# A change to a kernel

A Trainium2 kernel in raw Bass. Each change is traced through the code before it is run; then its result is given, and at the end why.

## The inputs

From the reference program:

~~~python
D_MODEL = 2048
BATCH = 1
SEQ = 512
DEPTH = 1
GRID_W = 64
CTX_LEN = 256
EPS = 1e-6
N_MOD = 6
M_HEADS = 4
M_HEAD_DIM = 256
M_WIDTH = M_HEADS * M_HEAD_DIM
M_CHUNK = 64
M_GATES = 4 * M_HEADS
M_COLS = 4 * M_WIDTH + M_GATES
CV_WIDTH = D_MODEL - M_WIDTH
CV_KSIZE = 31
CV_COLS = 2 * CV_WIDTH
D_MIX = M_WIDTH + CV_WIDTH
N_COLS = M_COLS + CV_COLS
PEER_HEADS = 8
PEER_NKEYS = 128
PEER_EXPERTS = PEER_NKEYS * PEER_NKEYS
PEER_QDIM = 256
PEER_HALF = PEER_QDIM // 2
PEER_TOPK = 16
PEER_BLOCK = 128
kernel_name = 'hybrid_mlstm_conformer_peer_dit'
_drawn_inputs = setup_inputs
def setup_inputs(seed: int = 0) -> dict:
    key = jax.random.key(seed)
    ks = jax.random.split(key, 24)
    D = D_MODEL
    def nrm(k, shape, s):
        return jax.random.normal(k, shape, jnp.float32) * s
    gate_base = jnp.concatenate([jnp.zeros((M_HEADS,), jnp.float32), jnp.linspace(3.0, 6.0, M_HEADS, dtype=jnp.float32),
                                 jnp.zeros((M_HEADS,), jnp.float32), jnp.linspace(3.0, 6.0, M_HEADS, dtype=jnp.float32)])
    return {
        'x': nrm(ks[0], (BATCH, SEQ, D), 1.0),
        'c': nrm(ks[1], (BATCH, D), 1.0),
        'ctx': nrm(ks[2], (BATCH, CTX_LEN, D), 1.0),
        'c_ctx': nrm(ks[3], (D,), 1.0),
        'w_mod': nrm(ks[4], (DEPTH, D, N_MOD * D), 0.5 * D ** -0.5),
        'b_mod': nrm(ks[5], (DEPTH, N_MOD * D), 0.02),
        'g_mix': 1.0 + nrm(ks[6], (DEPTH, D), 0.02),
        'g_ffn': 1.0 + nrm(ks[7], (DEPTH, D), 0.02),
        'w_in': nrm(ks[8], (DEPTH, D, N_COLS), D ** -0.5),
        'b_gate': gate_base + nrm(ks[9], (DEPTH, M_GATES), 0.1),
        'g_mhn': 1.0 + nrm(ks[10], (DEPTH, M_WIDTH), 0.02),
        'conv_w': nrm(ks[11], (DEPTH, CV_KSIZE, CV_WIDTH), CV_KSIZE ** -0.5),
        'conv_b': nrm(ks[12], (DEPTH, CV_WIDTH), 0.02),
        'cn_g': 1.0 + nrm(ks[13], (DEPTH, CV_WIDTH), 0.02),
        'cn_b': nrm(ks[14], (DEPTH, CV_WIDTH), 0.02),
        'w_out': nrm(ks[15], (DEPTH, D_MIX, D), D_MIX ** -0.5),
        'w_query': nrm(ks[16], (DEPTH, D, PEER_HEADS * PEER_QDIM), D ** -0.5),
        'sub_keys': nrm(ks[17], (DEPTH, 2, PEER_NKEYS, PEER_HALF), PEER_HALF ** -0.5),
        'u_emb': nrm(ks[18], (DEPTH, PEER_EXPERTS, D), D ** -0.5),
        'v_emb': nrm(ks[19], (DEPTH, PEER_EXPERTS, D), 1.0),
        'g_final': 1.0 + nrm(ks[20], (D,), 0.02),
    }
def setup_inputs(seed=0):
    import zlib
    import numpy as np
    out = dict(_drawn_inputs(seed))
    spreads = {}
    factors = {'g_mix': 3.34,
     'g_mhn': 67.899,
     'conv_b': 4.159,
     'cn_g': 56.284,
     'cn_b': 60.404,
     'g_final': 23.435,
     'g_ffn': 11.752}
    for name, (base, spread) in spreads.items():
        noise = np.random.default_rng([zlib.crc32(name.encode()), seed]).standard_normal(out[name].shape)
        drawn = base * np.exp(spread * noise) if base else spread * noise
        out[name] = __import__('jax').numpy.asarray(drawn.astype(out[name].dtype))
    for name, factor in factors.items():
        out[name] = (out[name] * factor).astype(out[name].dtype)
    return out
~~~

## The kernel

This version passes the check below. Parts that the changes do not touch are left out, as marked.

~~~python
import concourse.bass as bass
from concourse import mybir
from contextlib import ExitStack
F32 = mybir.dt.float32
F32R = mybir.dt.float32r
BF16 = mybir.dt.bfloat16
U32 = mybir.dt.uint32
ALU = mybir.AluOpType
ACT = mybir.ActivationFunctionType
AX = mybir.AxisListType
P = 128
D = 2048
KT = D // P
T = 512
C = 256
L = T + C
LT, CT = T // P, C // P
NB = 512
QT = KT // 4
GRID_W, ROWS = 64, T // 64
# ... lines 21 to 23 left out
GATES = 4 * HEADS
GATE0 = 4 * MW
CONV0 = GATE0 + GATES
CW = D - MW
CTILES = CW // P
TAPS = 31
PADW = GRID_W + TAPS - 1
# ... lines 31 to 34 left out
U0 = 16
# ... lines 36 to 41 left out
GROUPS = NK // GROUP
PRE = 44
# ... lines 44 to 55 stand in the diff
    return 32 + WO_R + 4 * (b - PAIRED) + ROW_ORDER.index(q) + 1
BANK_ORDER = (0, 4, 1, 2, 5, 3)
CONV_TURN = 10
def hybrid_layer(nc, x, c, ctx_in, c_ctx, w_mod, b_mod, g_mix, g_ffn, w_in, w_gate, b_gate, g_mhn, conv_w, conv_b,
                 cn_g, cn_b, w_out, w_query, keys_t, u_t, u_rows, v_t, v_rows, g_final, out):
    mod_dram = nc.dram_tensor("mod_rows", [4 * D], F32)
# ... lines 62 to 69 left out
    with ExitStack() as ctx:
        def sem(name):
            return ctx.enter_context(nc.semaphore(name))
        def region(name, words, stack=ctx):
            return stack.enter_context(nc.sbuf_tensor(name, [P, words], F32))
        ident = region("ident", P)[:, :]
# ... lines 76 to 84 left out
        with ExitStack() as parts:
            ring_lo = region("ring_lo", 8192, parts)[:, :].rearrange("p (q w) -> p q w", q=4)
        R0 = region("ring", 8192)[:, :]
        with ExitStack() as mixer:
            low = region("low", 28696, mixer)
            top = region("top", 12312, mixer)
            conv_col = region("conv_col", CTILES * TAPS, mixer)[:, :]
            chan_col = region("chan_col", 32, mixer)[:, :]
            c_silu = region("c_silu", 32, mixer)[:, :]
            gate_w = region("gate_w", KT * GATES, mixer)[:, :]
# ... lines 95 to 98 left out
            row_place = region("m_rows", T, mixer)[:, :]
            col_place = region("gate_cols", 10 * 64, mixer)[:, :]
        with ExitStack() as heads:
            region("heads_low_place", 20504, heads)
            pick = region("pick", 8 * P, heads)[:, :].rearrange("p (r m) -> p r m", m=P)
# ... lines 104 to 109 stand in the diff
            w_hi = region("w_hi", 4096, project)[:, :].rearrange("p (s w) -> p s w", s=2)
        with ExitStack() as output:
            mix_place = region("mix_hi", 8192, output)[:, :]
            mix_hi = mix_place.rearrange("p (f t) -> p f t", t=T)
# ... lines 114 to 139 left out
        with ExitStack() as sweep:
            acc = region("acc", JD * D, sweep)[:, :].rearrange("p (j n) -> p j n", j=JD)
            region("rows_a_place", D, sweep)
# ... lines 143 to 145 left out
            x2_dense = region("x2_dense", JD * D, sweep)[:, :].rearrange("p (j n) -> p j n", j=JD)
            region("split_rows_place", 2048 + 8192 + 2096 + 2048, sweep)
# ... lines 148 to 162 stand in the diff
        xT = low[:, 12288:24576].rearrange("p (k t) -> p k t", t=L)
        UPW = ROWS * PADW
        u_pad = top[:, 0:4 * UPW].rearrange("p (c r w) -> p c r w", r=ROWS, w=PADW)
        row_buf_b = top[:, 3072:4096].rearrange("p (b n) -> p b n", b=2)
        spill = top[:, 0:3072]
        spill_q = top[:, 8216:10264].rearrange("p (m t) -> p m t", t=T)
# ... lines 169 to 224 left out
        bank = ctx.enter_context(nc.psum_tensor("bank", [P, 8, 512], F32))
        bank_rows = bank[:, 0:4, :].rearrange("p b n -> p (b n)")
        ssq, rms, rstd = stat[:, 0:6], stat[:, 6:12], stat[:, 12:18]
# ... lines 228 to 230 left out
        consts_made = sem("consts_made")
# ... lines 232 to 234 left out
        quarter_full = [sem(f"quarter_full{q}") for q in range(4)]
        quarter_used = sem("quarter_used")
        setup_cols = sem("setup_cols")
        csig_made = sem("csig_made")
        dve_a = sem("dve_a")
        crep_made = sem("crep_made")
        x_squared = sem("x_squared")
        modulated1 = sem("modulated1")
# ... lines 243 to 250 stand in the diff
        spill_stored = sem("spill_stored")
        ln_squared = sem("ln_squared")
# ... lines 253 to 272 left out
        mod_bank_free = sem("mod_bank_free")
        h_made = sem("h_made")
        tr_full = sem("tr_full")
        tr_free = sem("tr_free")
        set_free = sem("set_free")
# ... lines 278 to 298 left out
        row_copied = sem("row_copied")
        mod_summed = sem("mod_summed")
# ... lines 301 to 363 left out
        y_squared = sem("y_squared")
        y_made = sem("y_made")
# ... lines 366 to 383 stand in the diff
            def part(w, b, q):
                return w[b, q, :, :].rearrange("p (k n) -> p k n", n=NB)
# ... lines 386 to 393 stand in the diff
                    sp.wait_ge(quarter_used, rows_used_up(15, r - WO_R))
# ... lines 395 to 430 stand in the diff
            for r in range(4 * PAIRED + 6, WO_R):
                in_load(r)
            def row_load(b, q):
                if b > PAIRED:
                    sp.wait_ge(quarter_used, rows_used_up(b - 1, q))
                elif q < 3:
                    sp.wait_ge(quarter_used, weights_used(WO_R - 3 + q))
# ... lines 438 to 444 stand in the diff
            sp.wait_ge(spill_stored, 16 * 6)
            def qk_load(h):
# ... lines 447 to 530 left out
        def _(pool):
            nc.gpsimd.memset(ident, 0.0).then_inc(consts_made, 1)
            nc.gpsimd.memset(mask, 0.0).then_inc(consts_made, 1)
            nc.gpsimd.memset(mean_w, 1.0 / CW).then_inc(consts_made, 1)
            nc.gpsimd.memset(eps_col, EPS)
            nc.gpsimd.memset(one_col, 1.0)
            nc.gpsimd.iota(iota, pattern=[[1, P]], base=0, channel_multiplier=0,
                           allow_small_or_imprecise_dtypes=True).then_inc(consts_made, 1)
            pool.wait_ge(consts_made, 4)
            nc.gpsimd.affine_select(out=ident, in_=ident, compare_op=ALU.not_equal, fill=1.0, base=0,
                                    pattern=[[-1, P]], channel_multiplier=1).then_inc(consts_made, 1)
            nc.gpsimd.affine_select(out=mask[:, 0, :], in_=mask[:, 0, :], compare_op=ALU.is_ge, fill=BIG, base=0,
# ... lines 543 to 564 stand in the diff
                    for c in range(4):
                        glu_product(0, c, u_pad[:, c, :, TAPS // 2:TAPS // 2 + GRID_W])
                        if c % 2:
                            pool.wait_ge(glu_used, c + 1)
                            pool.sem_inc(glu_done, 1)
                if r == 20:
                    pool.wait_ge(set_free, 6)
                    pool.wait_ge(conv_step, 2 * TAPS)
# ... lines 573 to 657 left out
        def _(act):
# ... lines 659 to 662 left out
            act.dma_start(mix_rows[48:64, :], g_ffn[0, :].rearrange("(r n) -> r n", n=P)).then_inc(rows_loaded, 16)
# ... lines 664 to 666 left out
            act.dma_start(conv_rows, conv_w[0, :, :]).then_inc(rows_loaded, 16)
            act.sem_inc(set_free, 2)
            act.wait_ge(setup_cols, 1)
            nc.scalar.activation(c_sig, bank[:, 0, 0:32], ACT.Sigmoid).then_inc(csig_made, 1)
            act.wait_ge(consts_made, 7)
            def mean_square(i):
# ... lines 673 to 715 stand in the diff
            act.dma_start(keysT, keys_t[:, :, :]).then_inc(rows_loaded, 16)
            act.dma_start(gate_b, b_gate[0, :].unsqueeze(1)).then_inc(rows_loaded, 16)
            def take_rows(b):
# ... lines 719 to 721 left out
                nc.scalar.activation(row_acc[b % 4], bank[:, 3 + 4 * (b % 2), :], ACT.Copy).then_inc(row_taken, 1)
            def store_rows(g):
                act.wait_ge(row_meaned, g + 1)
                nc.scalar.activation(row_place, bank[:, 2 + 4 * g, :], ACT.Copy, scale=float(CW)).then_inc(mrow_made, 1)
# ... lines 726 to 739 left out
            def empty_set(j):
# ... lines 741 to 752 left out
                if j < 6:
                    nc.scalar.activation(buf, src, ACT.Copy, scale=HD ** -0.5).then_inc(set_free, 1)
                else:
                    nc.scalar.activation(buf, src, ACT.Sigmoid).then_inc(set_free, 1)
                act.wait_ge(set_free, 2 + j + 1)
                dst = q_dram if j < 6 else o_dram
                act.dma_start(dst[:, 4 * (j % 2):4 * (j % 2) + 4, :], buf).then_inc(spill_stored, 16)
# ... lines 760 to 768 stand in the diff
                        if j:
# ... lines 770 to 772 left out
            def empty_kv(n):
                spilled(4 + n)
                if n == 1:
                    act.wait_ge(conv_step, 8 * TAPS)
# ... lines 777 to 855 left out
            for h in range(HEADS):
# ... lines 857 to 862 left out
                for d in range(2):
# ... lines 864 to 867 left out
                    for s in range(6):
                        g = g_col[:, s, r:r + 1]
                        if s >= LT:
                            last = nc.scalar.activation(probT[:, d, s, :], bank[:, 2 + d, :], ACT.Exp, bias=g,
                                                        scale=-1.0)
                        else:
                            lo, hi = ((s + 1) * P, T) if d == 0 else (0, s * P)
                            if hi > lo:
                                nc.scalar.activation(probT[:, d, s, lo:hi], bank[:, 2 + d, lo:hi], ACT.Exp, bias=g,
                                                     scale=-1.0)
# ... lines 878 to 897 left out
            act.wait_ge(quarter_used, weights_used(WO_R))
            split_hi(act, WO_R + 2)
            for f in range(8):
                act.wait_ge(ht_mixed, f + 1)
                nc.scalar.activation(mix_hi[:, f, :].bitcast(F32R), oT[:, f, :], ACT.Copy).then_inc(ht_hi, 1)
            split_hi(act, WO_R + 3)
            def square2(j, b, step):
                n = 4 * b + j
                act.wait_ge(wo_step, step)
                if n:
# ... lines 908 to 914 stand in the diff
                    split_hi(act, r + 2)
                if r % 4 == 1 and r > WO_R + 4:
                    b = (r - WO_R) // 4 - 1
# ... lines 918 to 924 stand in the diff
            for j in range(LT):
                square2(j, 3, 24 + 2 * j + 2)
                act.wait_ge(x2_squared, 12 + j + 1)
                nc.scalar.activation(rms2[:, j:j + 1], hssq[:, 4 * j + 3:4 * j + 4], ACT.Sqrt, bias=ssq2[:, j:j + 1],
                                     scale=1.0 / D).then_inc(x2_rms, 1)
            def h2_part(k):
                act.wait_ge(tr2_full, k + 1)
                nc.scalar.activation(h2_hi[:, k, :, :].bitcast(F32R),
                                     bank[:, k % 4, :].rearrange("p (j t) -> p j t", j=LT), ACT.Identity,
                                     bias=h2_shift[:, k:k + 1], scale=h2_scale[:, k:k + 1]).then_inc(tr2_hi, 1)
# ... lines 935 to 937 left out
            def copy_scores(b):
# ... lines 939 to 942 left out
                for m in range(4):
                    last = nc.scalar.activation(score[:, :, 4 * b + m, :],
                                                bank[:, s + m, :].rearrange("p (j n) -> p j n", j=LT), ACT.Copy)
                last.then_inc(score_copied, 1)
            def copy_h2():
                act.wait_ge(score_copied, 4)
                nc.scalar.activation(bank_rows[:, D - P:D], iota, ACT.Copy).then_inc(h2s_made, 1)
                nc.scalar.activation(bank_rows[:, 0:D - P], h2_sparse[:, 0:D - P], ACT.Copy).then_inc(h2s_made, 1)
# ... lines 951 to 957 stand in the diff
                for h in range(2):
                    for k in (4 * r + 3 + 2 * h, 4 * r + 4 + 2 * h):
# ... lines 960 to 966 stand in the diff
                    if r == 3:
# ... lines 968 to 972 left out
            def store_neurons(n, s):
                act.wait_ge(gelu_made, n + 1)
                act.dma_start(neuron_dram[bass.ds(n, 1), :, :].rearrange("a p t -> p (a t)"), neuron_out[:, s, :])\
# ... lines 976 to 982 stand in the diff
            def neurons(unit, q, store=True, wait=True):
# ... lines 984 to 1063 left out
            for o in range(4 * JD):
# ... lines 1065 to 1068 left out
                nc.scalar.activation(square_s[:, D:D + NB], acc[:, j, q * NB:(q + 1) * NB], ACT.Square,
                                     accum_out=hssq[:, 4 * j + q:4 * j + q + 1]).then_inc(y_squared, 1)
# ... lines 1071 to 1076 left out
        def _(dve):
            dve.sem_inc(mod_bank_free, 2)
            dve.wait_ge(csig_made, 1)
            nc.vector.tensor_tensor(c_silu, bank[:, 0, 0:32], c_sig, ALU.mult).then_inc(dve_a, 1)
            dve.wait_ge(dve_a, 1)
            nc.vector.tensor_copy(c_rep.rearrange("p k (v r) -> p k v r", v=2),
                                  c_silu.rearrange("p (v k) -> p k v", v=2).unsqueeze(3)
                                  .to_broadcast([P, KT, 2, 16])).then_inc(crep_made, 1)
            for w in range(2):
                nc.vector.tensor_reduce(pick_col[:, w:w + 1], ident[:, 16 * w::32], AX.X, ALU.add)\
                    .then_inc(crep_made, 1)
# ... lines 1088 to 1128 stand in the diff
                if q == 0:
                    dve.wait_ge(set_free, b + 3)
                for kk in range(QT):
# ... lines 1132 to 1134 left out
                    if q == 0 and kk == 0:
                        nc.vector.tensor_scalar(rows, ring[:, 3, kk, :], factor, None, ALU.mult).then_inc(row_added, 1)
# ... lines 1137 to 1145 left out
            def conv_turn(n):
# ... lines 1147 to 1149 left out
                if t - 5 < 4 * PAIRED:
                    dve.wait_ge(whi_made, t + 1)
                    sum_rows(t - 5)
# ... lines 1153 to 1158 stand in the diff
                    for cc in range(2):
                        n = 2 * TAPS * pair + 2 * tap + cc
# ... lines 1161 to 1249 left out
            def head_square(h, j):
# ... lines 1251 to 1254 left out
                nc.vector.tensor_tensor_reduce(out=gate_w, in0=hs, in1=hs, scale=1.0, scalar=0.0,
                                               op0=ALU.mult, op1=ALU.add,
                                               accum_out=hssq[:, 4 * j + h:4 * j + h + 1])\
# ... lines 1258 to 1336 left out
            def add_out(b, j):
                part = x2[:, j, b * NB:(b + 1) * NB]
# ... lines 1339 to 1376 left out
            for k in range(KT):
                dve.wait_ge(tr2_hi, k + 1)
                part = bank[:, k % 4, :]
# ... lines 1380 to 1547 left out
            def flush(unit, j):
                src = full_bank(unit, j)
                part = acc[:, j, (unit % 4) * NB:(unit % 4 + 1) * NB]
# ... lines 1551 to 1555 left out
            def merge(unit, j):
                q = unit % 4
                o = JD * q + j
                part = acc[:, j, q * NB:(q + 1) * NB]
# ... lines 1560 to 1640 left out
        def _(pe):
            mm = nc.tensor.matmul
            pe.wait_ge(consts_made, 5)
            pe.wait_ge(c_loaded, 32)
            nc.tensor.transpose(bank[:, 0, 0:32], vec_rows, ident[0:32, 0:32]).then_inc(setup_cols, 1)
# ... lines 1646 to 1656 stand in the diff
                    last = mm(out_, left[a].bitcast(F32R), right[b].bitcast(F32R), start=start and n == 0,
                              stop=stop and n == 2)
                return last
            def row_quarter(n, at, q, final=3):
                for j in range(QT):
# ... lines 1662 to 1729 stand in the diff
                            if k == 0 and j > 1 and m == 3:
                                pe.wait_ge(row_taken, j - 1)
                            last = mm3(bank[:, 4 * par + m, :], weight_parts(r, kk, slice(m * P, (m + 1) * P)),
                                       h_parts(k, slice(0, T)), k == 0, k == KT - 1)
                    last.then_inc(quarter_used, 1)
                    if r == 20:
                        pe.wait_ge(set_free, j + 2)
# ... lines 1737 to 1743 left out
            def kv_block(n):
                for q in range(4):
# ... lines 1746 to 1777 left out
                    last.then_inc(quarter_used, 1)
# ... lines 1779 to 1783 left out
                    if r == KV_R + 10:
                        norm_pass(CTILES + 2, ln_square_sum)
# ... lines 1786 to 1791 stand in the diff
            pe.wait_ge(gate_split_made, 2)
            pe.wait_ge(ln_std_made, 1)
            for k in range(KT):
                w = [gate_split[:, h, k * GATES:(k + 1) * GATES] for h in range(2)]
                mm3(bank[0:GATES, 6, :], w, h_parts(k, slice(0, T)), k == 0, k == KT - 1)
# ... lines 1797 to 2038 left out
    w_in = laid['w_in'][0]
# ... lines 2040 to 2059 left out
~~~

## The check

Each version is built for the chip and then run in the instruction-level simulator with its race detector on. The run must end, and the outputs must be finite and agree with the reference within bounds. A version can fail by a data race, a semaphore race, a deadlock, NaN or inf, wrong values, a read of memory that it has not written, or a refusal by the build. The simulator fills memory that was never written with NaN and refuses most reads of bytes that still belong to an earlier tile. The race detector takes semaphore waits and drains, with what follows from them, as order. Queue order serves between TensorE's matmuls and transposes, except in the row-tile case below; on another engine it does not order a compute instruction's write after an earlier compute instruction's read, whatever the distance. It also counts as data races, when nothing orders them, two engines on one PSUM bank and 32-partition quadrant, reads included; two matmuls from different row tiles of one tiling mode into one bank and quadrant; and two Pool instructions in which different Q7 cores both read or both write the same 16 partitions, the cores being counted from each operand's start partition. A wait on an engine's compute instruction covers its earlier compute instructions. Most reads of SBUF or PSUM bytes last written under another tensor's name are refused, padding included.

## Change 1, to the kernel above

~~~diff
--- before.py
+++ after.py
@@ -44,12 +44,22 @@
 CHUNK_UNITS = 12
 GROUPS_AT = (0, 0, 2, 1, 2, 1, 2, 2, 1, 2, 1, 2)
 PAIRED, KV_R, WO_R = 8, 32, 48
-MOD1, MOD2, WO, WQ = 0, 24, 32, 36
+FIRST = 4
+MOD1 = 8
+MOD2 = (22, 23, 23, 8)
+WO = tuple(n + 8 for n in MOD2)
+WQ = tuple(n + 4 for n in WO)
+def mod_block(i):
+    return i // 2 + 4 * (i % 2)
+def row_used(n):
+    return n + 1 + max(0, n // 8 - 1)
 def ring_place(r):
     if r < WO_R:
-        return r % 3, MOD1 + 8 + r // 3
-    return (r - WO_R) % 4, WO + (r - WO_R) // 4
+        return r % 3, MOD1 + r // 3 - (2 if r % 3 == 0 else 1)
+    return (r - WO_R) % 4, WO[(r - WO_R) % 4] + (r - WO_R) // 4
 def weights_used(r):
+    if r < 2:
+        return row_used(8 * r + 15) + 1
     return 32 + r + 1 if r < WO_R else 32 + WO_R + 32 + r - WO_R + 1
 ROW_ORDER = (0, 1, 3, 2)
 def rows_used_up(b, q):
@@ -104,6 +114,9 @@
             region("heads_top_place", 28696 - 20504 - 8 * P + 12312 + CTILES * TAPS + 64 + 3 * KT * GATES + 1 + KT * 32 + P,
                    heads)
             m_split = region("m_split", T, heads)[:, :]
+        with ExitStack() as begin:
+            region("begin_place", 28696 + 8192, begin)
+            first_lo = region("first_lo", 4096, begin)[:, :].rearrange("p (s w) -> p s w", s=2)
         with ExitStack() as project:
             hT_hi = region("hT_hi", KT * L, project)[:, :].rearrange("p (k t) -> p k t", t=L)
             hT_lo = region("hT_lo", KT * L, project)[:, :].rearrange("p (k t) -> p k t", t=L)
@@ -148,15 +161,16 @@
             g_final_row = region("g_final_row", D, sweep)[:, :]
             ga2_last = region("ga2_last", NB, sweep)[:, :]
         ring = R0.rearrange("p (q k n) -> p q k n", q=4, n=NB)
-        x_slot = [top[:, i * D:(i + 1) * D] for i in range(6)]
+        x_slot = [top[:, i * D:(i + 1) * D] for i in (0, 1, 2, 3, 2, 3)]
+        first_w = top[:, 8192:12288].rearrange("p (s w) -> p s w", s=2)
         vec_rows = low[0:32, 0:P]
         chan_rows = low[0:32, P:2 * P]
         mix_rows = low[0:64, 2 * P:3 * P]
         conv_rows = low[0:TAPS, 1024:2048]
-        square_out = low[:, 2048:4096]
-        pick_col = low[:, 8448:8450]
-        c_sig = low[:, 8456:8488]
-        mix_col = low[:, 8488:8536]
+        square_out = [low[:, 10240:12288]] * LT + [top[:, 0:2048]] * CT
+        pick_col = gate_w[:, 0:2]
+        c_sig = gate_w[:, 8:40]
+        mix_col = gate_w[:, 64:112]
         row_buf_a = low[:, 9216:10240].rearrange("p (b n) -> p b n", b=2)
         mod_col = soft[:, 0:64].rearrange("p (k v) -> p k v", v=2)
         h2_scale, h2_shift, ffn_col = soft[:, 0:16], soft[:, 16:32], soft[:, 64:80]
@@ -243,8 +257,7 @@
         h_hi = sem("h_hi")
         h_split = sem("h_split")
         whi_made = sem("whi_made")
-        first_hi = sem("first_hi")
-        first_split = sem("first_split")
+        first_full = [sem(f"first_full{s}") for s in range(2)]
         wsplit_made = sem("wsplit_made")
         gate_split_made = sem("gate_split_made")
         kv_free = sem("kv_free")
@@ -366,18 +379,23 @@
         out_stored = sem("out_stored")
         def weight_slot(r):
             return (w_hi if r < WO_R else wo_first if r < WO_R + 2 else wo_hi)[:, r % 2, :]
+        def weight_words(r):
+            return first_w[:, r % 2, :] if r < FIRST else ring[:, ring_place(r)[0], :, :].rearrange("p k n -> p (k n)")
+        def weight_rest(r):
+            return first_lo[:, r % 2, :] if r < FIRST else ring_lo[:, ring_place(r)[0], :]
         def split_hi(act, r):
-            at, loads = ring_place(r)
-            act.wait_ge(quarter_full[at], 16 * (loads + 1))
+            if r < FIRST:
+                act.wait_ge(first_full[r % 2], 16 * (r // 2 + 1))
+            else:
+                at, loads = ring_place(r)
+                act.wait_ge(quarter_full[at], 16 * (loads + 1))
             if r >= 2:
                 act.wait_ge(quarter_used, weights_used(r - 2))
-            nc.scalar.activation(weight_slot(r).bitcast(F32R), ring[:, at, :, :].rearrange("p k n -> p (k n)"),
-                                 ACT.Copy).then_inc(whi_made, 1)
+            nc.scalar.activation(weight_slot(r).bitcast(F32R), weight_words(r), ACT.Copy).then_inc(whi_made, 1)
         def split_lo(pool, r):
-            at = ring_place(r)[0]
             pool.wait_ge(whi_made, r + 1)
-            nc.gpsimd.tensor_tensor(ring_lo[:, at, :].bitcast(F32R), ring[:, at, :, :].rearrange("p k n -> p (k n)"),
-                                    weight_slot(r), op=ALU.subtract).then_inc(wsplit_made, 1)
+            nc.gpsimd.tensor_tensor(weight_rest(r).bitcast(F32R), weight_words(r), weight_slot(r),
+                                    op=ALU.subtract).then_inc(wsplit_made, 1)
         block = ctx.enter_context(nc.Block())
         @block.sync
         def _(sp):
@@ -386,8 +404,8 @@
             def load(at, src):
                 sp.dma_start(ring[:, at, :, :], src).then_inc(quarter_full[at], 16)
             def weight_load(r, src):
-                if r < 3:
-                    sp.wait_ge(quarter_used, 28 + r + 1)
+                if r < FIRST + 3:
+                    sp.wait_ge(quarter_used, row_used(28 + r % 3))
                 elif r < WO_R:
                     sp.wait_ge(quarter_used, weights_used(r - 3))
                 elif r < WO_R + 4:
@@ -395,36 +413,42 @@
                 else:
                     sp.wait_ge(quarter_used, weights_used(r - 4))
                 load(ring_place(r)[0], src)
-            for q in range(4):
-                load(q, part(w_mod, 0, q))
             def x_load(i):
                 src = x[0, i * P:(i + 1) * P, :] if i < LT else ctx_in[0, (i - LT) * P:(i - LT + 1) * P, :]
                 sp.dma_start(x_slot[i], src).then_inc(x_loaded[i], 16)
-            x_load(0)
-            x_load(1)
-            for b in range(1, 8):
+            def first_load(r):
+                if r >= 2:
+                    sp.wait_ge(quarter_used, weights_used(r - 2))
+                sp.dma_start(first_w[:, r % 2, :], w_in[0, r, :, :]).then_inc(first_full[r % 2], 16)
+            for i in range(8):
                 for q in range(4):
-                    sp.wait_ge(quarter_used, b * 4 + (q - 3))
-                    load(q, part(w_mod, b, q))
-                if b <= 4:
-                    x_load(b + 1)
+                    if i:
+                        sp.wait_ge(quarter_used, row_used(4 * i + q - 4))
+                    load(q, part(w_mod, mod_block(i), q))
+                if i == 0:
+                    for t in range(LT):
+                        x_load(t)
+                if i % 2 == 0:
+                    first_load(i // 2)
             def in_load(r):
                 weight_load(r, part(w_in, r // 4, r % 4))
             def row_halves(r):
                 b, q = r // 4, r % 4
                 for h in range(2):
                     if r == 0:
-                        sp.wait_ge(quarter_used, 32)
+                        sp.wait_ge(quarter_used, row_used(31))
                     else:
                         sp.wait_ge(row_added, 4 * (r - 1) + 2 * (h + 1))
                     sp.dma_start(ring[:, 3, 2 * h:2 * h + 2, :],
                                  part(w_mod, 8 + b, q)[:, 2 * h:2 * h + 2, :])\
                       .then_inc(row_full[h], 16)
-            for r in range(3):
-                in_load(r)
+            in_load(4)
+            for i in range(LT, LT + CT):
+                sp.wait_ge(tr_full, 4 * LT)
+                x_load(i)
+            in_load(5)
+            in_load(6)
             row_halves(0)
-            for r in range(3, 7):
-                in_load(r)
             for r in range(1, 4 * PAIRED):
                 row_halves(r)
                 in_load(r + 6)
@@ -438,7 +462,6 @@
                 else:
                     sp.wait_ge(row_added, 16 * PAIRED)
                 load(q, part(w_mod, 8 + b, q))
-            sp.sem_inc(quarter_full[3], 16 * (MOD2 - 8))
             for q in ROW_ORDER[0:3]:
                 row_load(8, q)
             sp.wait_ge(quarter_used, weights_used(WO_R - 1))
@@ -543,22 +566,15 @@
                                     pattern=[[1, P]], channel_multiplier=-1).then_inc(consts_made, 1)
             nc.gpsimd.affine_select(out=mask[:, 1, :], in_=mask[:, 1, :], compare_op=ALU.is_ge, fill=BIG, base=0,
                                     pattern=[[-1, P]], channel_multiplier=1).then_inc(consts_made, 1)
-            pool.wait_ge(tr_full, 24)
-            nc.gpsimd.memset(top[:, 0:4 * UPW], 0.0).then_inc(consts_made, 1)
-            for kk in range(QT):
-                at = slice(kk * NB, (kk + 1) * NB)
-                if kk < QT - 1:
-                    pool.wait_ge(first_hi, kk + 1)
-                else:
-                    pool.wait_ge(whi_made, 1)
-                nc.gpsimd.tensor_tensor(ring_lo[:, 0, at].bitcast(F32R), ring[:, 0, kk, :], weight_slot(0)[:, at],
-                                        op=ALU.subtract).then_inc(first_split if kk < QT - 1 else wsplit_made, 1)
             def glu_product(half, c, dst):
                 nc.gpsimd.tensor_tensor(out=dst, in0=glu[:, 0, c, :].rearrange("p (r w) -> p r w", w=GRID_W),
                                         in1=glu[:, 1, c, :].rearrange("p (r w) -> p r w", w=GRID_W),
                                         op=ALU.mult).then_inc(glu_used, 1)
-            for r in range(1, WO_R):
+            for r in range(WO_R):
                 split_lo(pool, r)
+                if r == 6:
+                    pool.wait_ge(x_squared, LT + CT)
+                    nc.gpsimd.memset(top[:, 0:4 * UPW], 0.0).then_inc(consts_made, 1)
                 if r == 9:
                     pool.wait_ge(set_free, 4)
                     pool.wait_ge(consts_made, 8)
@@ -673,43 +689,43 @@
                 act.wait_ge(x_loaded[i], 16)
                 if i:
                     act.wait_ge(x_squared, i)
-                nc.scalar.activation(square_out, x_slot[i], ACT.Square, accum_out=ssq[:, i:i + 1])\
+                nc.scalar.activation(square_out[i], x_slot[i], ACT.Square, accum_out=ssq[:, i:i + 1])\
                     .then_inc(x_squared, 1)
                 act.wait_ge(x_squared, i + 1)
                 nc.scalar.activation(rms[:, i:i + 1], ssq[:, i:i + 1], ACT.Sqrt, bias=eps_col, scale=1.0 / D)\
                     .then_inc(x_rms, 1)
-            def transposed(i):
+            def transposed(i, g):
+                n = 4 * i + g
+                act.wait_ge(tr_full, n + 1)
+                nc.scalar.activation(xT[:, 4 * g:4 * g + 4, i * P:(i + 1) * P],
+                                     bank[:, g if i < LT else (n - 4 * LT) % 3, :].rearrange("p (k t) -> p k t", k=4),
+                                     ACT.Copy).then_inc(tr_free, 1)
+            def rows_copied(i):
+                act.wait_ge(quarter_used, row_used(4 * i + 3))
+                nc.scalar.activation(row_buf_a[:, i % 2, :], bank[:, 4 + i % 2, :], ACT.Copy).then_inc(row_copied, 1)
+            def token_hi(k):
+                act.wait_ge(modulated1, k + 1)
+                nc.scalar.activation(hT_hi[:, k, 0:T].bitcast(F32R), xT[:, k, 0:T], ACT.Copy).then_inc(h_hi, 1)
+            def context_hi(k):
+                act.wait_ge(modulated1, KT + k + 1)
+                nc.scalar.activation(hT_hi[:, k, T:L].bitcast(F32R), xT[:, k, T:L], ACT.Copy).then_inc(h_hi, 1)
+            rows_copied(0)
+            for i in range(LT):
+                mean_square(i)
+            for i in range(LT):
                 for g in range(4):
-                    act.wait_ge(tr_full, 4 * i + g + 1)
-                    nc.scalar.activation(xT[:, 4 * g:4 * g + 4, i * P:(i + 1) * P],
-                                         bank[:, 4 + g, :].rearrange("p (k t) -> p k t", k=4), ACT.Copy)\
-                        .then_inc(tr_free, 1)
-            for b in range(8):
-                if b == 1:
-                    mean_square(0)
-                    mean_square(1)
-                if b >= 2:
-                    transposed(b - 2)
-                act.wait_ge(quarter_used, 4 * (b + 1))
-                nc.scalar.activation(row_buf_a[:, b % 2, :], bank[:, 2 * (b % 2) + 1, :], ACT.Copy)\
-                    .then_inc(row_copied, 1)
-                if 1 <= b <= 4:
-                    mean_square(b + 1)
-            for k in range(KT):
-                act.wait_ge(modulated1, 2 * (k + 1))
-                nc.scalar.activation(hT_hi[:, k, :].bitcast(F32R), xT[:, k, :], ACT.Copy).then_inc(h_hi, 1)
-                if k == 0:
-                    act.wait_ge(quarter_full[0], 16 * (ring_place(0)[1] + 1))
-                    for kk in range(QT):
-                        at = slice(kk * NB, (kk + 1) * NB)
-                        nc.scalar.activation(weight_slot(0)[:, at].bitcast(F32R), ring[:, 0, kk, :], ACT.Copy)\
-                            .then_inc(first_hi if kk < QT - 1 else whi_made, 1)
-                if k == 3:
-                    split_hi(act, 1)
-                if k == 8:
-                    split_hi(act, 2)
-                if k == 12:
-                    split_hi(act, 3)
+                    transposed(i, g)
+            split_hi(act, 0)
+            rows_copied(1)
+            for p in range(4):
+                for k in range(4 * p, 4 * p + 4):
+                    token_hi(k)
+                if p < 3:
+                    rows_copied(2 * p + 2)
+                    split_hi(act, p + 1)
+                    rows_copied(2 * p + 3)
+            mean_square(LT)
+            mean_square(LT + 1)
             act.dma_start(gate_w, w_gate[:, :])\
                .then_inc(rows_loaded, 16)
             act.dma_start(bias_rows, b_mod[0, 2 * D:].rearrange("(r n) -> r n", n=P)).then_inc(rows_loaded, 16)
@@ -760,9 +776,16 @@
             for j in range(PAIRED):
                 for q in range(4):
                     r = 4 * j + q
+                    if r < 2:
+                        continue
+                    if r in (4, 5):
+                        for n in range(4):
+                            transposed(LT + r - 4, n)
                     act.wait_ge(quarter_used, weights_used(r))
-                    if r > 1:
-                        split_hi(act, r + 2)
+                    split_hi(act, r + 2)
+                    if 6 <= r < 10:
+                        for k in range(4 * r - 24, 4 * r - 20):
+                            context_hi(k)
                     if q == 2:
                         if j == 5:
                             store_rows(0)
@@ -908,7 +931,7 @@
                     act.wait_ge(x2_squared, n)
                 nc.scalar.activation(square2_out, x2[:, j, b * NB:(b + 1) * NB], ACT.Square,
                                      accum_out=hssq[:, 4 * j + b:4 * j + b + 1]).then_inc(x2_squared, 1)
-            landed = 16 * WQ
+            landed = [16 * n for n in WQ]
             for r in range(WO_R + 2, WO_R + 15):
                 act.wait_ge(quarter_used, weights_used(r))
                 if r + 2 < WO_R + 16:
@@ -918,7 +941,7 @@
                     for j in range(LT):
                         square2(j, b, 8 * b + 5 + j)
             act.wait_ge(ht_lo, 8)
-            act.wait_ge(quarter_full[0], landed + 16)
+            act.wait_ge(quarter_full[0], landed[0] + 16)
             hi_half(0, 0)
             hi_half(0, 1)
             act.wait_ge(a2_made, 3)
@@ -951,7 +974,7 @@
                 nc.scalar.activation(h2_last, h2_sparse[:, D - P:D], ACT.Copy).then_inc(h2s_made, 1)
             for k in range(3):
                 h2_part(k)
-            act.wait_ge(quarter_full[1], landed + 16)
+            act.wait_ge(quarter_full[1], landed[1] + 16)
             hi_half(1, 0)
             hi_half(1, 1)
             for r in range(U0):
@@ -960,7 +983,7 @@
                         if k < KT:
                             h2_part(k)
                     if h == 0:
-                        act.wait_ge(quarter_full[(r + 2) % 4], landed + 16 * ((r + 2) // 4 + 1))
+                        act.wait_ge(quarter_full[(r + 2) % 4], landed[(r + 2) % 4] + 16 * ((r + 2) // 4 + 1))
                     act.wait_ge(split_used, 2 * r + h + 1)
                     hi_half((r + 2) % 4, h)
                 if r % 4 == 3:
@@ -976,7 +999,7 @@
                    .then_inc(neuron_stored[s], 16)
             def next_hi(unit, q, h):
                 if h == 0:
-                    act.wait_ge(quarter_full[(q + 2) % 4], unit * 4 + (landed + 16 * (U0 // 4) + 16 - 4 * q
+                    act.wait_ge(quarter_full[(q + 2) % 4], unit * 4 + (landed[(q + 2) % 4] + 16 * (U0 // 4) + 16 - 4 * q
                                                                         + 16 * ((q + 2) // 4)))
                 act.wait_ge(split_used, unit * 2 + (2 * U0 + h + 1))
                 hi_half((q + 2) % 4, h)
@@ -1088,41 +1111,48 @@
             def normalise(i):
                 dve.wait_ge(x_rms, i + 1)
                 nc.vector.reciprocal(rstd[:, i:i + 1], rms[:, i:i + 1]).then_inc(dve_a, 1)
-                dve.wait_ge(dve_a, 2 + i + (i >= 2))
+                dve.wait_ge(dve_a, 2 + i if i < LT else 7 + i)
                 nc.vector.tensor_scalar(x_slot[i], x_slot[i], rstd[:, i:i + 1], None, ALU.mult).then_inc(h_made, 1)
-            normalise(0)
-            normalise(1)
+            for i in range(LT):
+                normalise(i)
             dve.wait_ge(setup_cols, 2)
-            nc.vector.tensor_copy(chan_col, bank[:, 5, 0:32])
-            nc.vector.tensor_copy(mix_col, bank[:, 6, 0:48])
-            nc.vector.tensor_copy(ffn_col, bank[:, 6, 48:64])
-            nc.vector.tensor_copy(conv_col, bank[:, 7, 0:CTILES * TAPS]).then_inc(dve_a, 1)
-            dve.wait_ge(dve_a, 4)
-            for b in range(8):
-                dve.wait_ge(mod_summed, b + 1)
+            nc.vector.tensor_copy(chan_col, bank[:, 7, 0:32])
+            nc.vector.tensor_copy(mix_col, bank[:, 7, 64:112])
+            nc.vector.tensor_copy(ffn_col, bank[:, 7, 112:128])
+            nc.vector.tensor_copy(conv_col, bank[:, 7, 128:128 + CTILES * TAPS]).then_inc(dve_a, 1)
+            dve.wait_ge(dve_a, 6)
+            def modulate(k, v, at):
+                nc.vector.tensor_scalar(xT[:, k, at], xT[:, k, at], mod_col[:, KT + k, v:v + 1], mod_col[:, k, v:v + 1],
+                                        ALU.mult, ALU.add).then_inc(modulated1, 1)
+            def rest1(k, at, count):
+                dve.wait_ge(h_hi, count)
+                nc.vector.tensor_tensor(hT_lo[:, k, at].bitcast(F32R), xT[:, k, at], hT_hi[:, k, at], ALU.subtract)\
+                    .then_inc(h_split, 1)
+            for i in range(8):
+                b = mod_block(i)
+                dve.wait_ge(mod_summed, i + 1)
                 nc.vector.tensor_tensor(mod_col[:, 4 * b:4 * b + 4, :],
-                                        bank[:, 2 * (b % 2), 0:8].rearrange("p (k v) -> p k v", v=2),
+                                        bank[:, 6, 16 * (i % 2):16 * (i % 2) + 8].rearrange("p (k v) -> p k v", v=2),
                                         mix_col[:, 4 * b:4 * b + 4].unsqueeze(2).to_broadcast([P, 4, 2]), ALU.add)\
                     .then_inc(mod_bank_free, 1)
-                if b < 4:
-                    normalise(b + 2)
-            dve.wait_ge(mod_bank_free, 2 + 8)
-            nc.vector.scalar_tensor_tensor(mod_col[:, KT:2 * KT, :], mod_col[:, KT:2 * KT, :], 1.0,
-                                           mix_col[:, 32:48].unsqueeze(2).to_broadcast([P, KT, 2]), ALU.add,
-                                           ALU.mult).then_inc(dve_a, 1)
-            dve.wait_ge(dve_a, 9)
-            dve.wait_ge(tr_free, 24)
-            def rest1(k):
-                dve.wait_ge(h_hi, k + 1)
-                nc.vector.tensor_tensor(hT_lo[:, k, :].bitcast(F32R), xT[:, k, :], hT_hi[:, k, :], ALU.subtract)\
-                    .then_inc(h_split, 1)
-            for k in range(KT):
-                for v, at in enumerate((slice(0, T), slice(T, L))):
-                    nc.vector.tensor_scalar(xT[:, k, at], xT[:, k, at], mod_col[:, KT + k, v:v + 1],
-                                            mod_col[:, k, v:v + 1], ALU.mult, ALU.add).then_inc(modulated1, 1)
-                if k:
-                    rest1(k - 1)
-            rest1(KT - 1)
+                if i % 2 == 0:
+                    continue
+                p = i // 2
+                scale = mod_col[:, KT + 4 * p:KT + 4 * p + 4, :]
+                dve.wait_ge(mod_bank_free, 2 + i + 1)
+                nc.vector.scalar_tensor_tensor(scale, scale, 1.0,
+                                               mix_col[:, 32 + 4 * p:36 + 4 * p].unsqueeze(2).to_broadcast([P, 4, 2]),
+                                               ALU.add, ALU.mult).then_inc(dve_a, 1)
+                dve.wait_ge(dve_a, 7 + p)
+                if p == 0:
+                    dve.wait_ge(tr_free, 4 * LT)
+                for k in range(4 * p, 4 * p + 4):
+                    modulate(k, 0, slice(0, T))
+                    if k % 4:
+                        rest1(k - 1, slice(0, T), k)
+                rest1(4 * p + 3, slice(0, T), 4 * p + 4)
+            for i in range(LT, LT + CT):
+                normalise(i)
             def sum_rows(r):
                 b, q = r // 4, r % 4
                 rows = bank[:, 3 + 4 * (b % 2), :]
@@ -1153,6 +1183,13 @@
                 dve.wait_ge(wsplit_made, t + 1)
             for r in range(CONV_TURN - 5):
                 sum_rows(r)
+                if r == 1:
+                    dve.wait_ge(tr_free, 4 * (LT + CT))
+                    for k in range(KT):
+                        modulate(k, 1, slice(T, L))
+                if r == 4:
+                    for k in range(KT):
+                        rest1(k, slice(T, L), KT + k + 1)
             for pair in range(CTILES // 2):
                 dve.wait_ge(glu_done, pair + 1)
                 for tap in range(TAPS):
@@ -1646,11 +1683,11 @@
             pe.wait_ge(crep_made, 3)
             def setup_columns():
                 pe.wait_ge(rows_loaded, 16 * 8)
-                nc.tensor.transpose(bank[:, 5, 0:32], chan_rows, ident[0:32, 0:32])
-                nc.tensor.transpose(bank[:, 6, 0:64], mix_rows, ident[0:64, 0:64])
+                nc.tensor.transpose(bank[:, 7, 0:32], chan_rows, ident[0:32, 0:32])
+                nc.tensor.transpose(bank[:, 7, 64:128], mix_rows, ident[0:64, 0:64])
                 for f in range(CTILES):
-                    last = nc.tensor.transpose(bank[:, 7, TAPS * f:TAPS * (f + 1)], conv_rows[:, f * P:(f + 1) * P],
-                                               ident[0:TAPS, 0:TAPS])
+                    last = nc.tensor.transpose(bank[:, 7, P + TAPS * f:P + TAPS * (f + 1)],
+                                               conv_rows[:, f * P:(f + 1) * P], ident[0:TAPS, 0:TAPS])
                 last.then_inc(setup_cols, 1)
             def mm3(out_, left, right, start, stop):
                 for n, (a, b) in enumerate(((0, 0), (0, 1), (1, 0))):
@@ -1662,68 +1699,82 @@
                     last = mm(bank[32 * j:32 * j + 32, n, :], c_rep[:, q * QT + j, :], ring[:, at, j, :],
                               start=q == 0, stop=q == final, tile_position=(0, 32 * j))
                 last.then_inc(quarter_used, 1)
-            def mod_columns(b):
-                pe.wait_ge(row_copied, b + 1)
-                pe.wait_ge(mod_bank_free, b + 1)
+            def mod_columns(i):
+                pe.wait_ge(row_copied, i + 1)
+                pe.wait_ge(mod_bank_free, i + 1)
                 for c4 in range(4):
-                    last = mm(bank[:, 2 * (b % 2), 2 * c4:2 * c4 + 2], row_buf_a[:, b % 2, c4 * P:(c4 + 1) * P],
-                              pick_col, start=True, stop=True)
+                    at = 16 * (i % 2) + 2 * c4
+                    last = mm(bank[:, 6, at:at + 2], row_buf_a[:, i % 2, c4 * P:(c4 + 1) * P], pick_col,
+                              start=True, stop=True)
                 last.then_inc(mod_summed, 1)
             def turn_x(i, g):
+                n = 4 * i + g
                 pe.wait_ge(h_made, i + 1)
-                if i:
-                    pe.wait_ge(tr_free, 4 * (i - 1) + g + 1)
+                if i >= LT:
+                    pe.wait_ge(tr_free, max(4 * LT, n - 2))
+                elif i:
+                    pe.wait_ge(tr_free, n - 3)
                 for k in range(4):
                     kk = 4 * g + k
-                    last = nc.tensor.transpose(bank[:, 4 + g, k * P:(k + 1) * P], x_slot[i][:, kk * P:(kk + 1) * P],
-                                               ident)
+                    last = nc.tensor.transpose(bank[:, g if i < LT else (n - 4 * LT) % 3, k * P:(k + 1) * P],
+                                               x_slot[i][:, kk * P:(kk + 1) * P], ident)
                 last.then_inc(tr_full, 1)
-            for b in range(8):
-                for q in range(4):
-                    if b == 7:
-                        turn_x(5, q)
-                    pe.wait_ge(quarter_full[q], 16 * (b + 1))
-                    row_quarter(2 * (b % 2) + 1, q, q)
-                    if b and q == 0:
-                        mod_columns(b - 1)
-                    if b == 1 and q == 0:
-                        setup_columns()
-                    if b == 2 and q == 0:
-                        pe.wait_ge(dve_a, 4)
-                    if b < 7 and b >= 2:
-                        turn_x(b - 2, q)
+            def weight_parts(r, kk, at):
+                cols = slice(kk * NB + at.start, kk * NB + at.stop)
+                return [weight_slot(r)[:, cols], weight_rest(r)[:, cols]]
+            def h_parts(k, at):
+                return [hT_hi[:, k, at], hT_lo[:, k, at]]
+            def first_piece(r, kk, tiles=range(4)):
+                k = r * QT + kk
+                pe.wait_ge(wsplit_made, r + 1)
+                pe.wait_ge(h_split, k + 1)
+                for m in tiles:
+                    last = mm3(bank[:, m, :], weight_parts(r, kk, slice(m * P, (m + 1) * P)), h_parts(k, slice(0, T)),
+                               k == 0, k == KT - 1)
+                if kk == QT - 1 and 3 in tiles:
+                    last.then_inc(quarter_used, 1)
+            for n in range(32):
+                i, q = n // 4, n % 4
+                pe.wait_ge(quarter_full[q], 16 * (i + 1))
+                row_quarter(4 + i % 2, q, q)
+                if n == 4:
+                    setup_columns()
+                if i and q == 0:
+                    mod_columns(i - 1)
+                if i == 1:
+                    for g in range(4):
+                        turn_x(q, g)
+                if n >= 8 and n % 8 in (2, 4, 6, 7) and not (n == 30 or n == 31):
+                    first_piece(n // 8 - 1, (2, 4, 6, 7).index(n % 8))
+            first_piece(2, 2, (0, 1))
             mod_columns(7)
+            first_piece(2, 2, (2, 3))
+            first_piece(2, 3)
+            for kk in range(QT):
+                first_piece(3, kk)
             pe.wait_ge(mod_bank_free, 2 + 8)
             def row_unit(b, q, n):
-                pe.wait_ge(quarter_full[q], 16 * (MOD2 + b - PAIRED + 1))
+                pe.wait_ge(quarter_full[q], 16 * (MOD2[q] + b - PAIRED + 1))
                 row_quarter(n, q, q, ROW_ORDER[3])
-            def weight_parts(r, kk, at):
-                cols = slice(kk * NB + at.start, kk * NB + at.stop)
-                return [weight_slot(r)[:, cols], ring_lo[:, ring_place(r)[0], cols]]
-            def h_parts(k, at):
-                return [hT_hi[:, k, at], hT_lo[:, k, at]]
             def mean_rows(g):
                 pe.wait_ge(row_taken, 4 * (g + 1))
                 for b in range(4):
                     last = mm(bank[32 * b:32 * b + 32, 2 + 4 * g, :], mean_w[:, 0:32], row_acc[b], start=True, stop=True,
                               tile_position=(0, 32 * b))
                 last.then_inc(row_meaned, 1)
-            for j in range(PAIRED):
+            for j in range(1, PAIRED):
                 par = j % 2
                 pe.wait_ge(set_free, j + 1)
                 for q in range(4):
                     r = 4 * j + q
-                    if r:
-                        pe.wait_ge(wsplit_made, r + 1)
+                    pe.wait_ge(wsplit_made, r + 1)
                     for kk in range(QT):
                         k = q * QT + kk
-                        if r == 0:
-                            if kk < QT - 1:
-                                pe.wait_ge(first_split, kk + 1)
-                            else:
-                                pe.wait_ge(wsplit_made, 1)
-                        if j == 0:
-                            pe.wait_ge(h_split, k + 1)
+                        if r in (4, 5):
+                            pe.wait_ge(set_free, 3)
+                            turn_x(r, kk)
+                        if r == 8 and kk == 0:
+                            pe.wait_ge(tr_free, 4 * (LT + CT))
                         for m in range(4):
                             if k == 0 and j == 6 and m == 2:
                                 pe.wait_ge(mrow_made, 1)
@@ -1786,6 +1837,7 @@
             def norm_pass(count, tile_sum):
                 pe.wait_ge(ln_step, count)
                 mm(bank[:, 6, :], mean_w, tile_sum, start=True, stop=True).then_inc(pass_full, 1)
+            pe.wait_ge(h_split, 2 * KT)
             kv_block(0)
             kv_block(1)
             kv_block(2)
~~~

### Trace

**Step 1. Hunks in order.**
1. Constants: `FIRST`, `MOD1`, tuples `MOD2`, `WO`, `WQ`; `mod_block`, `row_used`; new `quarter_full` and `quarter_used` counts.
2. New region `first_lo`, 4096 words, 36888 words above the base.
3. `x_slot` 4 and 5 reuse slots 2 and 3; `first_w`; `square_out` moved; `pick_col`, `c_sig`, `mix_col` move into `gate_w`.
4. `first_hi`, `first_split` replaced by `first_full`.
5. `split_hi`, `split_lo` use `first_w`/`first_lo` for r < 4.
6. SP: new waits and load order; the `quarter_full[3]` bump is removed.
7. Pool: `u_pad` memset moved to r = 6, behind `x_squared`.
8. ACT: transposes from banks 0–3, rows from banks 4/5, `token_hi`, `context_hi`.
9. `landed` per quarter.
10. DVE: setup columns from bank 7, modulation sums from bank 6, split token and context work.
11. PE: setup into bank 7, `mod_columns` into bank 6, `first_piece`, context transposes, a wait on `h_split` 32.

**Step 2. `quarter_used`.** PE increments once per `row_quarter` and once per `first_piece` with kk = 3. Row n = 15 gives 16 = `row_used(15)`; piece 0 gives 17 = `weights_used(0)`. Row 16 gives 18 and row 23 gives 25; piece 1 gives 26 = `weights_used(1)`. Row 31 gives 34; pieces 2 and 3 give 35 and 36, equal to `32 + r + 1`. Formulas and increments agree.

**Step 3. `quarter_full`.** Each quarter has 8 loads first. r = 4 (slot 1), 5 (slot 2) and 6 (slot 0) each give `loads` = 8, a wait for 144, the ninth load. Slot 0 takes r = 6..45 (14 loads), slots 1 and 2 take 15 each, and slot 3 none on this semaphore: 22, 23, 23, 8, which is `MOD2`. With 8 in `MOD2[3]` the removed bump is not needed. `in_load(4)` waits `row_used(29)`, the last reader of slot 1.

**Step 4. Aliases.** `first_lo` lies on `top[:, 8192:12288]`, the bytes of `first_w`; the total 40984 is under `low` plus `top` (41008). The DMA writes under `top`; ACT reads; Pool waits `whi_made` and writes `first_lo`; PE waits `wsplit_made` and reads `first_lo`. `first_load(2)` waits 17, after PE's last read.
The printed lines put `hT_hi` on `low[0:12288]`, 768 words per k. `row_buf_a` (9216..10240) lies under k = 12 and 13. `token_hi(12)` waits `modulated1` 13, which follows `mod_summed` 8. `token_hi(0)` follows DVE's wait on `setup_cols` 2, so the setup rows are already read.
The DMA into `gate_w` follows `token_hi(15)`, which covers the printed reads of `pick_col` and `mix_col`. `x_load(4)` waits `tr_full` 16. `square_out[4]` on slot 0 follows ACT's own wait on `tr_full` 16. The memset of 3008 words waits `x_squared` 6. The place of `glu` is left out.

**Step 5. `dve_a` and progress.** `c_silu` gives 1, `normalise(0..3)` 2..5, the copies 6, the scales 7..10, `normalise(4)` 11 = `7 + 4`. PE at n = 8 needs `row_copied` 2, which needs `first_full[0]` 16, loaded at i = 0. Piece (0,0) at n = 10 needs `h_split` 1, which follows `mod_summed` 2 from n = 8. Piece (1,0) at n = 18 follows `mod_columns(3)` at n = 16, and piece (2,0) at n = 26 follows `split_hi(2)`. No cycle forms in these lines.

**Step 6. Banks 0–5 and 7.** `turn_x(1, 0)` has n = 4 and waits `tr_free` 1, the copy of bank 0. `first_piece` waits `h_split`, behind DVE's `tr_free` 16. Rows of block i overwrite bank `4 + i % 2` after `mod_columns(i - 2)` waited `row_copied` i − 1. Bank 7 is read after `setup_cols` 2; its transposes end at column 128 + 248 = 376 and do not accumulate. Each reuse has its wait.

**Step 7. Bank 6.** The old code alternated banks 0 and 2, so the two credits of `dve.sem_inc(mod_bank_free, 2)` stood for two banks. Now both halves sit in bank 6, at columns 0..8 and 16..24. The matmul output has 128 partitions (`row_buf_a[..., c4 * P:(c4 + 1) * P]`), so it covers all four quadrants, and so does the DVE read `bank[:, 6, ...]`. The Trainium skill, page "PSUM — Partial Sum Buffer", states that two engines on one bank and quadrant collide even at disjoint columns, and the check counts that as a data race.

Is DVE's read for i = 0 ordered before `mod_columns(1)` writes columns 16..24?
- DVE reads after `mod_summed` 1 and raises `mod_bank_free` to 3.
- `mod_columns(1)` waits `mod_bank_free` 2, met by the initial credit.
- PE's other waits on DVE up to n = 8 are `crep_made` 3 and `h_made` 4. Both come from instructions before the read.
- `row_copied` 2 and `tr_free` 12 come from ACT, whose waits so far are on `x_loaded`, `x_squared`, `tr_full`, `first_full`, `quarter_used` and setup semaphores. None follows the DVE read.
- SP's `quarter_full` loads wait only on `quarter_used`.
- The removed `pe.wait_ge(dve_a, 4)` guarded the setup copies, not this read.

The read waits for `mod_summed` 1 only, so it is not ordered after the write either. The pair is unordered.

Middle trips: `mod_columns(2)` at n = 12 follows `h_split` 1, which follows read 1, so it is ordered. `mod_columns(3)` at n = 16 waits 4 (reads 0 and 1) and follows `h_split` 4; read 2 comes after `rest1(3)` on DVE and is not covered. Last trip: `mod_columns(7)` waits 8 (reads 0..5) and follows `h_split` 11; read 6 comes after `rest1(11)` and is not covered. Every odd i repeats the conflict.

**Step 8. Context phase.** `turn_x(4, kk)` waits `set_free` 3 and uses banks 0, 1, 2, 0; n = 19 waits `tr_free` 17, the copy of n = 16. Block j = 1 uses banks 4–7 after `mod_bank_free` 10. At r = 8 PE waits `tr_free` 24 before banks 0–3. `context_hi(k)` waits `modulated1` 17 + k, and `h_split` reaches 16 + 16 = 32 for `kv_block`. The call site of `empty_set` is left out.

**Step 9. Legality.** `first_load` moves 2048 fp32 words per partition from SP without a cast. Pool's operands stay in SBUF. Each new DVE instruction has at most one PSUM input. Nothing printed calls for a refusal.

**Step 10. Weighing.** Counts, aliases and progress close on printed lines. The bank 6 pair of step 7 has no ordering wait on any schedule, and it is met early, at n = 8, before any output exists. The forecast is a data race between `mod_columns(1)` on TensorE and the first `tensor_tensor` read of bank 6 on VectorE.

Verdict before the run: it fails with a data race (chance of passing: 6 in 100).

### Result

The version failed with a data race.

~~~text
PsumBankConflict: PSUM bank conflict (core 0): PE WRITE(bank) and the earlier DVE READ(bank) both use PSUM bank 6, partitions 0-31, and nothing orders them: the earlier instruction is DVE instruction #17 and engine PE is only synchronized with DVE instructions through #12.
Prior Instruction I-5083 : DVE TensorTensor wait:S[mod_summed]>=1 out=[dt.float32@soft_set:[[96, 128], [1, 8]]] in=[dt.float32@bank_set+3072:[[4096, 128], [1, 8]], dt.float32@gate_w_set+64:[[256, 128], [1, 4], [0, 2]]] op=AluOpType.add  update:S[mod_bank_free]++1
Current Instruction I-11169 :  PE Matmult wait:S[mod_bank_free]>=2 out=[dt.float32@bank_set+3088:[[4096, 128], [1, 2]]] in=[dt.float32@gate_w_set:[[256, 128], [1, 2]], dt.float32@low_set+9728:[[28696, 128], [1, 128]]] start_tensor_calc=True stop_tensor_calc=True tile_size=(128, 128) tile_position=(0, 0) 
~~~

## Trying a fix

Step 7 found this fault. The message's DVE instruction #17 is the first `tensor_tensor` read of bank 6, raising `mod_bank_free`; the TensorE matmul waiting for 2 is `mod_columns(1)` at column 16. Waiting `i + 2` counts both credits and reads 0 to i − 1, covering every trip.

~~~diff
--- before.py
+++ after.py
@@ -1702,5 +1702,5 @@
             def mod_columns(i):
                 pe.wait_ge(row_copied, i + 1)
-                pe.wait_ge(mod_bank_free, i + 1)
+                pe.wait_ge(mod_bank_free, i + 2)
                 for c4 in range(4):
                     at = 16 * (i % 2) + 2 * c4
~~~

Each `mod_columns(i)` now follows read i − 1, and read i already waits for `mod_summed` i + 1, so accesses to bank 6 alternate. Read 2 needs `h_hi` 4 and read 6 needs `h_hi` 12; ACT gives both before the `row_copied` counts that PE already awaits, so no cycle appears. The eight reads still end at 10. The remaining risk is a hidden later fault, such as the moved `u_pad` memset against left-out uses of `top`. Chance of passing: 80 in 100.

The patched version passed the check.

The pass confirms that the new wait closes bank 6 on all eight trips, and that neither a cycle nor the feared `u_pad` fault appears in the check; the patched version was not run on a chip. The patch cures the fault and keeps the one-bank layout. It gives up the overlap of a read of one half with a write of the other, which one bank never allowed. No other printed place needs the same mend.

## Why change 1 failed

The deciding rule is the check's: two engines on one PSUM bank and quadrant must be ordered, whichever columns they touch. The Trainium skill, page "PSUM — Partial Sum Buffer", agrees. The passing kernel had the same wait for one more than the index, protected by alternating banks 0 and 2: the read that it left uncovered was in the other bank.

A chip would be harmed whenever the two overlap in time: that page reports an error status and wrong data for colliding reads (not run on a chip).

The trace in hindsight. Step 7 decided it, before the run. The counts 17, 26, 34 and 22, 23, 23, 8 recompute. The repeats at `mod_columns(3)` and `mod_columns(7)` were not reached by the failing run; in the patched version `mod_columns(i)` waits for read i − 1, which covers them. Steps 4 and 8 rested on left-out lines (`glu`, `empty_set`), and step 7's "None follows the DVE read" on the partly unprinted ACT setup. The patched version differs in a single wait and passes, which settles the doubts of steps 4 and 8 for the check; the message itself bears out step 7.

To carry over. When a PSUM double buffer on two banks is folded into two column ranges of one bank, recount the semaphore's initial credits: a wait that covers only the read two trips back by itself leaves the previous trip's read unordered against the new matmul in the same bank and quadrant.
